# Trunk layer: gated linear attention, squared-ReLU MLP, gated embedding add, final norm

A Trainium2 kernel in Tile, and a series of changes to it. Each change is traced through the code, then its result is given.

The kernel runs one trunk layer on 512 tokens: gated linear attention head by head, an up projection in 32 groups, a down projection in five slices of 512-row chunks, and a final phase that gates and adds a projected embedding and normalises. The tensor engine multiplies float32r high and low parts in three products into PSUM, seven-product block multiplication serves most MLP groups, and the scalar and vector engines split operands and evacuate banks. Weights arrive on the sync queue, while residuals, hidden activations and the projected embedding pass through DRAM tiles, mostly on the gpsimd queue. Large operands share 34 "s" slots, weight staging uses "raw", "whi" and "wlo", loaded activations use two "ld" buffers, and PSUM has six "mm" and two "at" banks. The scheduler derives semaphores from tile accesses, and a tile waits for its slot while earlier tiles of its tag hold all of that tag's slots.

## The inputs

The reference program's inputs, by name, type and shape:

~~~text
x: float32 [1, 512, 2048]
p: float32 [1, 1, 512, 256]
norm_mix: float32 [1, 2048]
norm_mlp: float32 [1, 2048]
norm_ple: float32 [1, 2048]
norm_final: float32 [2048]
w_up: float32 [1, 2048, 8192]
w_down: float32 [1, 8192, 2048]
w_ple_proj: float32 [1, 256, 2048]
w_ple_gate: float32 [1, 2048, 2048]
gla_w_in: float32 [1, 2048, 6160]
gla_w_gk2: float32 [1, 16, 1024]
gla_b_gk: float32 [1, 1024]
gla_gn: float32 [1, 512]
gla_w_out: float32 [1, 2048, 2048]
hgrn_lb_logits: float32 [1, 2048]
hgrn_w_in: float32 [0, 2048, 8192]
hgrn_gn: float32 [0, 128]
hgrn_w_out: float32 [0, 2048, 2048]
ssm_w_in: float32 [0, 2048, 10304]
ssm_conv_w: float32 [0, 4, 6144]
ssm_conv_b: float32 [0, 6144]
ssm_dt_bias: float32 [0, 64]
ssm_a_log: float32 [0, 64]
ssm_d: float32 [0, 64]
ssm_norm: float32 [0, 4096]
ssm_w_out: float32 [0, 4096, 2048]
~~~

## The kernel

This version passes the check below. Parts that the changes do not touch are left out, as marked.

~~~python
from contextlib import ExitStack
import numpy as np
import concourse.bass as bass
import concourse.tile as tile
from concourse import mybir
from concourse._compat import with_exitstack
F32 = mybir.dt.float32
F32R = mybir.dt.float32r
U8 = mybir.dt.uint8
I32 = mybir.dt.int32
AF = mybir.ActivationFunctionType
ALU = mybir.AluOpType
P = 128
T = 512
D = 2048
DFF = 8192
NK = D // P
NTT = T // P
H = 4
DK = 256
DV = 512
RANK = 16
PLE = 256
EPS = 1e-6
QUARTERS = (16, 4, 1)
REGIONS = ((0, 96), (96, 160), (160, 192))
NKP = NK // 2
HT = T // 2
NG = DFF // 256
SLICES = (4, 3, 3, 3, 3)
PLAIN = (0, 3, 7)
_INS = [
    "x", "p", "norm_mix", "norm_mlp", "norm_ple", "norm_final", "w_up", "w_down",
    "w_ple_proj", "w_ple_gate", "gla_w_in", "gla_w_gk2", "gla_b_gk", "gla_gn", "gla_w_out",
]
def shape_constants():
    ident = np.eye(P, dtype=np.float32)
    restart = np.ones((P, T), np.float32)
    restart[:, ::P] = 0.0
    s = np.arange(P)[:, None]
    masks = []
    for h in QUARTERS:
        m = np.zeros((P, 2, 192), np.float32)
        for i, (a, b) in enumerate(REGIONS):
            blk = np.arange(b - a) // ((3 - i) * h)
            m[:, :, a:b] = ((s // (4 * h) == blk) & (s % (4 * h) // h == i))[:, None, :]
        masks.append(m.reshape(P, -1))
    masks.append(np.tile(np.eye(P, dtype=np.float32), (1, NTT)))
    return ident, restart, np.ascontiguousarray(np.concatenate(masks, axis=1))
@with_exitstack
def trunk_kernel(ctx, tc, a, out):
    nc = tc.nc
    const = ctx.enter_context(tc.tile_pool(name="const", bufs=1))
    wpool = ctx.enter_context(tc.tile_pool(name="wpool", bufs=1))
    spool = ctx.enter_context(tc.tile_pool(name="spool", bufs=34))
    small = ctx.enter_context(tc.tile_pool(name="small", bufs=8))
    scope = ExitStack()
    acon = scope.enter_context(tc.tile_pool(name="acon", bufs=1))
    apool = scope.enter_context(tc.tile_pool(name="apool", bufs=2))
    mm = ctx.enter_context(tc.tile_pool(name="mm", bufs=6, space=bass.MemoryType.PSUM))
    at = ctx.enter_context(tc.tile_pool(name="at", bufs=2, space=bass.MemoryType.PSUM))
    dram = ctx.enter_context(tc.tile_pool(name="dram", bufs=1, space=bass.MemoryType.DRAM))
    def slot(shape, name, dtype=F32):
        return spool.tile(shape, dtype, tag="s", name=name)
    def tiny(shape, name):
        return small.tile(shape, F32, tag="tiny", name=name)
    def bank(name):
        return mm.tile([P, 512], F32, tag="mm", name=name)
    def abank(name):
        return at.tile([P, 512], F32, tag="at", name=name)
    ident = const.tile([P, P], F32, name="ident")
    nc.sync.dma_start(ident, a["c_ident"])
    ones = const.tile([P, P], F32, name="ones")
    nc.vector.memset(ones, 1.0)
    VOFF = {}
    vcols = const.tile([P, 64], F32, name="vcols")
    off = 0
    for n in ("norm_mix", "norm_mlp", "norm_ple", "gla_b_gk", "gla_gn"):
        VOFF[n] = off
        off += a[n].shape[1] // P
    vrows = [const.tile([n, P], F32, name=f"vrows{b}") for b, n in enumerate((16, off - 16))]
    for n in VOFF:
        k = a[n].shape[1] // P
        eng, dst = (nc.scalar, vrows[0]) if n == "norm_mix" else (nc.gpsimd, vrows[1][VOFF[n] - 16:VOFF[n] - 16 + k, :])
        eng.dma_start(dst, a[n].rearrange("o (k p) -> (o k) p", p=P))
    def vec_columns(b):
        n, o = ((16, 0), (off - 16, 16))[b]
        ps = bank(f"ps_vec{b}")
        nc.tensor.transpose(out=ps[:, :n], in_=vrows[b], identity=ident[:n, :n])
        nc.vector.tensor_copy(vcols[:, o:o + n], ps[:, :n])
    def vec(n, k):
        return vcols[:, VOFF[n] + k:VOFF[n] + k + 1]
    restart = acon.tile([P, T], F32, name="restart")
    masks = acon.tile([P, 384 * len(QUARTERS) + T], U8, name="masks")
    att_diag = acon.tile([P, T], F32, name="att_diag")
    warm = bank("ps_warm")
    for _ in range(9):
        nc.tensor.matmul(warm[:, :P], lhsT=ones, rhs=ones, start=True, stop=True)
    xT_d = dram.tile([NK, P, T], F32, name="xT_d")
    gated_d = dram.tile([NK, P, T], F32, name="gated_d")
    h_d = dram.tile([NKP, P, 2, T], F32, name="h_d")
    z_d = dram.tile([NG, P, 2, T], F32, name="z_d")
    pp_d = dram.tile([NTT, P, D], F32, name="pp_d")
    wpool.tile([P, 2048], F32, tag="raw", name="raw_size", bufs=3)
    def wtile(shape, tag, name, dtype=F32):
        return wpool.tile(shape, dtype, tag=tag, name=name, bufs={"raw": 3, "whi": 4, "wlo": 4, "ld": 2}[tag])
    def load_w(src, shape, name):
        raw = wtile(shape, "raw", f"raw_{name}")
        nc.sync.dma_start(raw, src)
        hi = wtile(shape, "whi", f"whi_{name}", F32R)
        nc.scalar.copy(hi, raw)
        lo = wtile(shape, "wlo", f"wlo_{name}", F32R)
        nc.vector.tensor_tensor(out=lo, in0=raw, in1=hi.bitcast(F32), op=ALU.subtract)
        return hi, lo
    def w_rows(w, k0, nk, c0, nc_):
        return w[k0 * P:(k0 + nk) * P, c0:c0 + nc_].rearrange("(k p) c -> p k c", p=P)
    def mm3(ps, wa, wb, first, last):
        nc.tensor.matmul(ps, lhsT=wa[0], rhs=wb[0], start=first, stop=False)
        nc.tensor.matmul(ps, lhsT=wa[0], rhs=wb[1], start=False, stop=False)
        nc.tensor.matmul(ps, lhsT=wa[1], rhs=wb[0], start=False, stop=last)
    def hl(t):
        return t[:, 0, :], t[:, 1, :]
    def step(bg):
        if bg is not None:
            next(bg, None)
    def proj_a(w, k0, xs, c0, ncols, evac, bg=None, name="pa"):
        n = len(xs)
        for g in range(ncols // 256):
            pss = [bank(f"ps_{name}{g}_{i}") for i in range(2)]
            for k4 in range(n // 4):
                hi, lo = load_w(w_rows(w, k0 + 4 * k4, 4, c0 + 256 * g, 256), [P, 4, 256], f"{name}{g}_{k4}")
                for kk in range(4):
                    k = 4 * k4 + kk
                    for i in range(2):
                        s = slice(i * P, (i + 1) * P)
                        mm3(pss[i], (hi[:, kk, s], lo[:, kk, s]), hl(xs[k]), k == 0, k == n - 1)
                step(bg)
            for i in range(2):
                evac(2 * g + i, pss[i])
    def proj_b(w, xs, c0, evac, bg=None, name="pb"):
        n = len(xs)
        pss = [bank(f"ps_{name}_{t}") for t in range(NTT)]
        for k2 in range(n // 2):
            hi, lo = load_w(w_rows(w, 2 * k2, 2, c0, 512), [P, 2, 512], f"{name}_{k2}")
            for kk in range(2):
                k = 2 * k2 + kk
                for t in range(NTT):
                    s = slice(t * P, (t + 1) * P)
                    xh, xl = hl(xs[k])
                    mm3(pss[t], (xh[:, s], xl[:, s]), (hi[:, kk, :], lo[:, kk, :]), k == 0, k == n - 1)
            step(bg)
        for t in range(NTT):
            evac(t, pss[t])
    def rstd_of(ssum, n, w, name):
        ms = tiny([P, w], f"ms_{name}")
        nc.vector.tensor_scalar(out=ms, in0=ssum, scalar1=1.0 / n, scalar2=EPS, op0=ALU.mult, op1=ALU.add)
        hb = small.tile([P, w], I32, tag="tiny", name=f"hb_{name}")
        nc.vector.tensor_single_scalar(hb, ms.bitcast(I32), 1, op=ALU.arith_shift_right)
        y = tiny([P, w], f"y0_{name}")
        nc.vector.tensor_scalar(
            out=y.bitcast(I32), in0=hb, scalar1=-1.0, scalar2=float(0x5F3759DF), op0=ALU.mult, op1=ALU.add)
        for i in range(3):
            u = tiny([P, w], f"u{i}_{name}")
            nc.vector.tensor_tensor(out=u, in0=y, in1=y, op=ALU.mult)
            nc.vector.scalar_tensor_tensor(out=u, in0=ms, scalar=-0.5, in1=u, op0=ALU.mult, op1=ALU.mult)
            y2 = tiny([P, w], f"y{i + 1}_{name}")
            nc.vector.scalar_tensor_tensor(out=y2, in0=u, scalar=1.5, in1=y, op0=ALU.add, op1=ALU.mult)
            y = y2
        return y
    def token_sums(sq, name):
        ps = abank(f"ps_ts_{name}")
        for t in range(NTT):
            nc.tensor.matmul(ps[:, t:t + 1], lhsT=sq[:, t * P:(t + 1) * P], rhs=ones[:, :1], start=True, stop=True)
        return ps[:, :NTT]
    def bcast(r, dst, name):
        dg = slot([P, NTT, P], f"dg_{name}")
        nc.vector.tensor_tensor(
            out=dg, in0=ident.unsqueeze(1).broadcast_to([P, NTT, P]),
            in1=r.unsqueeze(2).broadcast_to([P, NTT, P]), op=ALU.mult)
        ps = abank(f"ps_bc_{name}")
        nc.tensor.matmul(ps, lhsT=ones, rhs=dg.rearrange("p a b -> p (a b)"), start=True, stop=True)
        nc.scalar.copy(dst, ps)
    x2 = a["x"].rearrange("o t d -> (o t) d")
    w_in = a["gla_w_in"].rearrange("o k c -> (o k) c")
    rb = const.tile([P, T], F32, name="rb")
    rtok = const.tile([P, NTT], F32, name="rtok")
    rinv = const.tile([P, NTT], F32, name="rinv")
    ssq = const.tile([P, 8, NTT], F32, name="ssq")
    X = [None] * NK
    def load(shape, name):
        return wtile(shape, "ld", name)
    xc = [None] * (NK // 2)
    def x_load(cc):
        xc[cc] = slot([P, NTT, 256], f"x_{cc}")
        nc.sync.dma_start(xc[cc], x2[:, cc * 256:(cc + 1) * 256].rearrange("(j p) c -> p j c", p=P))
# ... lines 196 to 211 left out
    def x_squares(cc):
        junk = slot([P, NTT, 256], f"xsq_{cc}")
        for j in range(NTT):
            nc.scalar.activation(
                out=junk[:, j, :], in_=xc[cc][:, j, :], func=AF.Square, accum_out=ssq[:, cc, j:j + 1])
# ... lines 217 to 221 left out
    def evac_q(h):
        q[h] = slot([P, 2, T], f"q_{h}")
        def f(i, ps):
            nc.vector.scalar_tensor_tensor(
                out=q[h][:, i, :], in0=ps, scalar=DK ** -0.5, in1=rb, op0=ALU.mult, op1=ALU.mult)
        return f
    def evac_k(h):
        k_[h] = slot([P, 2, T], f"k_{h}")
        def f(i, ps):
            nc.vector.tensor_tensor(out=k_[h][:, i, :], in0=ps, in1=rb, op=ALU.mult)
        return f
    ps_lr = bank("ps_lr")
    pss = [bank(f"ps_qk0_{i}") for i in range(4)]
    wqk = [None] * (NK // 4)
    def qk_weights(k4):
        wqk[k4] = [
            load_w(w_rows(w_in, 4 * k4, 4, 1024 * b, 256), [P, 4, 256], f"qk0_{b}_{k4}") for b in range(2)]
    def low_rank(k):
        wt = ws[k // 8][:, k % 8, :]
        if k:
            nc.tensor.matmul(ps_lr[:96, :], lhsT=wt[:, :96], rhs=X[k][:, 1, :], start=False, stop=False)
        nc.tensor.matmul(ps_lr, lhsT=wt, rhs=X[k][:, 0, :], start=k == 0, stop=k == NK - 1)
        if not k:
            nc.tensor.matmul(ps_lr[:96, :], lhsT=wt[:, :96], rhs=X[k][:, 1, :], start=False, stop=False)
# ... lines 246 to 312 left out
    L = slot([P, T], "L", F32R)
# ... lines 314 to 340 left out
    AH = [None] * 3
    def scores(h):
# ... lines 343 to 362 left out
        def put64():
            nc.vector.tensor_copy(
                att_diag.rearrange("p (j t) -> p j t", t=P)[:64, :, 64:],
                ps[:64, :256].rearrange("p (j t) -> p j t", t=64))
        def make(n):
# ... lines 368 to 379 left out
            qt = apool.tile([P, 2, NTT, 192], F32, tag="qt", name=f"qt_{h}_{n}")
            def region(i):
                a, b = REGIONS[i]
                return qt.rearrange("p d j x -> p (d j) x")[:, :, a:b].rearrange(
                    "p g (b f t) -> p g b f t", f=3 - i, t=n)
            def later(x, i):
                return x.rearrange("p d (g b f t) -> p (d g) b f t", g=NTT, f=4, t=n)[:, :, :, i + 1:, :]
# ... lines 387 to 394 left out
        def use(n, kt, qt):
            pss = [abank(f"ps_l{n}_{h}_{b}") for b in range(2)]
            for j in range(NTT):
                for d in range(2):
                    nc.tensor.matmul(
                        pss[j // 2][:, (j % 2) * 192:(j % 2 + 1) * 192], lhsT=kt[:, d, j * P:(j + 1) * P],
                        rhs=qt[:, d, j, :], start=d == 0, stop=d == 1)
            return pss
        def put(n, pss):
            m0 = 384 * QUARTERS.index(n)
            for b in range(2):
                for i, (x, y) in enumerate(REGIONS):
                    def cut(t):
                        return t.rearrange("p (g x) -> p g x", g=2)[:, :, x:y].rearrange(
                            "p g (b f t) -> p g b f t", f=3 - i, t=n)
                    nc.vector.copy_predicated(
                        out=att_diag[:, b * 256:(b + 1) * 256].rearrange(
                            "p (g b f t) -> p g b f t", g=2, f=4, t=n)[:, :, :, i + 1:, :],
                        mask=cut(masks[:, m0:m0 + 384]), data=cut(pss[b][:, :384]))
# ... lines 414 to 446 left out
        def off(dst, sj, t0, nt):
            for d in range(2):
                nc.tensor.matmul(
                    dst, lhsT=ek[:, d, sj * P:(sj + 1) * P], rhs=eq[:, d, t0 * P:(t0 + nt) * P],
                    start=d == 0, stop=d == 1)
# ... lines 452 to 473 left out
    G = [None] * H
    def evac_v(h):
        v[h] = [None] * NTT
        def f(t, ps):
            r = rtok[:, t:t + 1]
            if t == NTT - 1:
                vt = slot([P, DV], f"v_{h}_{t}")
                nc.scalar.activation(out=vt, in_=ps, func=AF.Copy, scale=r)
            else:
                vt = slot([P, 2, DV], f"v_{h}_{t}", F32R)
                nc.scalar.activation(out=vt[:, 0, :], in_=ps, func=AF.Copy, scale=r)
                nc.vector.scalar_tensor_tensor(
                    out=vt[:, 1, :], in0=ps, scalar=r, in1=vt[:, 0, :].bitcast(F32), op0=ALU.mult, op1=ALU.subtract)
            v[h][t] = vt
# ... lines 488 to 490 left out
        def f(i, ps):
            g = G[h][i // 2]
            nc.vector.tensor_tensor(out=g[:, i % 2, :], in0=ps, in1=rb, op=ALU.mult)
            if i % 2:
                sg = slot([P, 2, T], f"sg_{h}_{i // 2}")
                nc.scalar.activation(out=sg, in_=g, func=AF.Sigmoid)
                for b in range(2):
                    nc.vector.scalar_tensor_tensor(
                        out=g[:, b, :], in0=sg[:, b, :], scalar=vec("gla_gn", i - 1 + b), in1=g[:, b, :],
                        op0=ALU.mult, op1=ALU.mult)
        return f
    GH = [None] * NK
    def load_gated(i):
        raw = slot([P, T], f"gr_{i}")
        nc.gpsimd.dma_start(raw, gated_d[i])
        split_gated(i, raw)
    def split_gated(i, src):
        t = slot([P, 2, T], f"GH_{i}", F32R)
        nc.scalar.copy(t[:, 0, :], src)
        nc.vector.tensor_tensor(out=t[:, 1, :], in0=src, in1=t[:, 0, :].bitcast(F32), op=ALU.subtract)
        GH[i] = t
    def outputs(h):
        acc = slot([P, T], f"oacc_{h}")
        ys = [slot([P, 2, T], f"y_{h}_{b}") for b in range(2)]
        for i in range(4):
            ps = bank(f"ps_o{h}_{i}")
            s = slice(i * P, (i + 1) * P)
            for j in range(3):
                mm3(ps[:, j * P:], (v[h][j][:, 0, s], v[h][j][:, 1, s]), hl(AH[j]), j == 0, False)
            nc.tensor.matmul(ps[:, 3 * P:], lhsT=v[h][3][:, s], rhs=att_diag[:, 3 * P:], start=False, stop=True)
            if i == 0:
                nc.scalar.activation(out=acc, in_=ps, func=AF.Square)
            else:
                sq = slot([P, T], f"osq_{h}_{i}")
                nc.scalar.activation(out=sq, in_=ps, func=AF.Square)
                nc.vector.tensor_tensor(out=acc, in0=acc, in1=sq, op=ALU.add)
            nc.vector.tensor_tensor(out=ys[i // 2][:, i % 2, :], in0=ps, in1=G[h][i // 2][:, i % 2, :], op=ALU.mult)
            yield
# ... lines 529 to 533 left out
        for i in range(4):
            y = ys[i // 2][:, i % 2, :]
            nc.vector.tensor_tensor(out=y, in0=y, in1=ro, op=ALU.mult)
            if h < H - 1:
                nc.gpsimd.dma_start(gated_d[4 * h + i], y)
            else:
                split_gated(4 * h + i, y)
        yield
    def chain(*gens):
        for g in gens:
            if g is not None:
                yield from g
    def drain(g):
        for _ in g:
            pass
    for h in range(H):
        if h:
# ... lines 551 to 554 left out
            bg = scores(h)
        else:
            bg = chain(decay(h), scores(h))
        proj_b(w_in, X, 2048 + 512 * h, evac_v(h), bg, f"v{h}")
# ... lines 559 to 562 left out
        load_gated(i)
        step(bg)
    drain(bg)
    scope.close()
    mpool = ctx.enter_context(tc.tile_pool(name="mpool", bufs=1))
    def spare_tile(shape, name):
        return mpool.tile(shape, F32, tag="d", name=name)
    def temp(name):
        return spare_tile([P, T], name)
    def wide(name):
        return mpool.tile([P, 8, HT], F32, tag="w", name=name)
    acc2 = mpool.tile([P, T], F32, tag="acc2", name="acc2")
    def add_squares(src, name, first):
        if first:
            nc.scalar.activation(out=acc2, in_=src, func=AF.Square)
        else:
            sq = temp(f"sq_{name}")
            nc.scalar.activation(out=sq, in_=src, func=AF.Square)
            nc.vector.tensor_tensor(out=acc2, in0=acc2, in1=sq, op=ALU.add)
    S3, S1, R2, R4, A11, A12, A22 = range(7)
    spare = {}
    def operand_slots(kp, name):
        sums_ = [slot([P, 4, HT], f"{name}S{p}_{kp}", F32R) for p in range(2)]
        if kp % 2 == 0:
            b_ = [slot([P, 4, HT], f"{name}A{p}_{kp}", F32R) for p in range(2)]
            spare[name] = b_
            runs = [[(0, 3, b_[p][:, 0:3, :])] for p in range(2)]
        else:
            e = slot([P, 4, HT], f"{name}A_{kp}", F32R)
            b_ = spare[name]
# ... lines 593 to 598 left out
    def operands(kp, u, d, name):
        sums_, runs, ops = operand_slots(kp, name)
        ub = u.rearrange("p k (h t) -> p (k h) t", h=2)
        nc.vector.tensor_tensor(out=d[:, 0:2, :], in0=ub[:, 0:2, :], in1=ub[:, 1:4:2, :], op=ALU.subtract)
        nc.vector.tensor_tensor(out=d[:, 2, :], in0=ub[:, 0, :], in1=d[:, 1, :], op=ALU.subtract)
        nc.vector.tensor_tensor(out=d[:, 3, :], in0=ub[:, 2, :], in1=d[:, 2, :], op=ALU.subtract)
        nc.scalar.copy(sums_[0], d)
        nc.vector.tensor_tensor(out=sums_[1], in0=d, in1=sums_[0].bitcast(F32), op=ALU.subtract)
        for (o, n, hi), (_, _, lo) in zip(*runs):
            for first, m, blk in ((0, 1, 0), (1, 1, 2), (2, 1, 3)) if n < 3 else ((0, 1, 0), (1, 2, 2)):
                if not o <= first < o + n:
                    continue
                src = ub[:, blk:blk + m, :]
                f = first - o
                nc.scalar.copy(hi[:, f:f + m, :], src)
                nc.vector.tensor_tensor(
                    out=lo[:, f:f + m, :], in0=src, in1=hi[:, f:f + m, :].bitcast(F32), op=ALU.subtract)
        return ops
    late = {}
    XOPS = [None] * NKP
    def evac_out(i, ps):
        kp = i // 2
        if i % 2 == 0:
            late["x"] = load([P, 2, T], f"xres_{kp}")
            nc.gpsimd.dma_start(late["x"], xT_d[i:i + 2].rearrange("k p t -> p k t"))
            if kp == 5:
                late["s"] = wtile([P, 2, 2, T], "raw", "u_late")
            if kp in (5, 6):
                late["u"] = late["s"][:, kp - 5, :, :]
            else:
                late["w"] = wide(f"u_{kp}")
                late["u"] = late["w"][:, 0:4, :].rearrange("p (a h) t -> p a (h t)", a=2)
            late[kp] = late["u"]
        h = late["x"][:, i % 2, :]
        nc.vector.tensor_tensor(out=h, in0=ps, in1=h, op=ALU.add)
        nc.vector.scalar_tensor_tensor(
            out=late["u"][:, i % 2, :], in0=h, scalar=vec("norm_mlp", i), in1=rb, op0=ALU.mult, op1=ALU.mult)
        add_squares(h, f"mlp_{i}", i == 0)
        if i % 2:
            nc.gpsimd.dma_start(h_d[kp], late["x"])
            if kp < 5:
                XOPS[kp] = operands(kp, late["u"], late["w"][:, 4:8, :], "X")
    w_out = a["gla_w_out"].rearrange("o k c -> (o k) c")
    proj_a(w_out, 0, GH, 0, D, evac_out, None, "wo")
    for kp in (5, 6, 7):
        XOPS[kp] = operands(kp, late[kp], late["w"][:, 4:8, :], "X")
    f2 = mpool.tile([P, T], F32, tag="f2", name="f2")
    g2 = mpool.tile([P, T], F32, tag="g2", name="g2")
    def rest_of_scale():
        ssum = token_sums(acc2, "mlp")
        ms = tiny([P, NTT], "ms2")
        nc.vector.tensor_scalar(out=ms, in0=ssum, scalar1=1.0 / D, scalar2=EPS, op0=ALU.mult, op1=ALU.add)
        r = rstd_of(ssum, D, NTT, "mlp")
        f = tiny([P, NTT], "f")
        nc.vector.tensor_tensor(out=f, in0=r, in1=rinv, op=ALU.mult)
        ft = tiny([P, NTT], "ft")
        nc.vector.tensor_tensor(out=ft, in0=f, in1=f, op=ALU.mult)
        bcast(ft, f2, "f2")
        gi_ = tiny([P, NTT], "gi")
        nc.vector.tensor_tensor(out=gi_, in0=ms, in1=r, op=ALU.mult)
        nc.vector.tensor_tensor(out=gi_, in0=gi_, in1=rtok, op=ALU.mult)
        gt = tiny([P, NTT], "gt")
        nc.vector.tensor_tensor(out=gt, in0=gi_, in1=gi_, op=ALU.mult)
        bcast(gt, g2, "g2")
    w_up = a["w_up"].rearrange("o k c -> (o k) c")
    w_dn = a["w_down"].rearrange("o k c -> (o k) c")
    B11, T1, T3, B22, B21, T2, T4 = range(1, 8)
    PRODUCTS = ((A11, B11), (R2, T2), (S3, T3), (S1, T1), (A12, B21), (R4, B22), (A22, T4))
    BANK = ((0, 0), (0, 1), (1, 0), (1, 1), (2, 0), (2, 1), (3, 0))
    def group_banks(g, name):
        out_ = []
        for b in range(4):
            pool, tag = (at, "at") if g % 2 and b > 1 else (mm, "mm")
            out_.append(pool.tile([P, 2, HT], F32, tag=tag, name=f"ps_{name}_{b}"))
        return out_
    def chunk_sums(w, k4, g, name):
        raw = wtile([P, 2, 8, P], "raw", f"raw_{name}")
        rows = raw.rearrange("p q (k b n) c -> p (q k) b (n c)", k=2, b=2)
        nc.sync.dma_start(rows[:, :, 0, :], w_rows(w, 4 * k4, 4, 256 * g, 256))
        tc.keep_in_program_order(nc.vector.tensor_tensor(
            out=raw[:, :, 2:4, :], in0=raw[:, :, 1:5:3, :], in1=raw[:, :, 0:1, :].broadcast_to([P, 2, 2, P]),
            op=ALU.add))
        nc.vector.tensor_tensor(out=raw[:, :, 6, :], in0=raw[:, :, 2, :], in1=raw[:, :, 4, :], op=ALU.add)
        nc.vector.tensor_tensor(out=raw[:, :, 7, :], in0=raw[:, :, 6, :], in1=raw[:, :, 5, :], op=ALU.add)
        return raw
    def chunk(ps, raw, k4, xops, first, last, name):
        for q_ in range(2):
            hi = wtile([P, 8, P], "whi", f"whi_{name}_{q_}", F32R)
            nc.scalar.copy(hi[:, 1:8, :], raw[:, q_, 1:8, :])
            lo = wtile([P, 8, P], "wlo", f"wlo_{name}_{q_}", F32R)
            nc.vector.tensor_tensor(
                out=lo[:, 1:8, :], in0=raw[:, q_, 1:8, :], in1=hi[:, 1:8, :].bitcast(F32), op=ALU.subtract)
            for n, (xa, wb) in enumerate(PRODUCTS):
                b, half = BANK[n]
                xh, xl = xops[2 * k4 + q_][xa]
                dst = ps[b][:, half, :]
                nc.tensor.matmul(
                    dst, lhsT=hi[:, wb, :], rhs=xh, start=first and q_ == 0 and half == 0, stop=False)
                nc.tensor.matmul(dst, lhsT=hi[:, wb, :], rhs=xl, start=False, stop=False)
                nc.tensor.matmul(
                    dst, lhsT=lo[:, wb, :], rhs=xh, start=False, stop=last and q_ == 1 and (b == 3 or half == 1))
    def combine(ps, name):
        e = wide(f"e_{name}")
        nc.scalar.copy(e[:, 4, :], ps[0][:, 0, :])
        nc.vector.tensor_tensor(out=e[:, 7, :], in0=ps[0][:, 1, :], in1=e[:, 4, :], op=ALU.subtract)
        nc.vector.tensor_tensor(out=e[:, 6, :], in0=e[:, 7, :], in1=ps[1][:, 0, :], op=ALU.subtract)
        nc.vector.tensor_tensor(
            out=e[:, 3:6:2, :], in0=ps[1][:, 1:2, :].broadcast_to([P, 2, HT]), in1=e[:, 6:8, :], op=ALU.add)
        nc.vector.tensor_tensor(out=e[:, 0:3:2, :], in0=ps[2], in1=e[:, 4:6, :], op=ALU.add)
        nc.vector.tensor_tensor(out=e[:, 1, :], in0=ps[3][:, 0, :], in1=e[:, 6, :], op=ALU.subtract)
        return e[:, 0:4, :].rearrange("p (f h) t -> p f (h t)", f=2)
    def hidden(g, ps):
        z = combine(ps, f"up{g}")
        nc.scalar.activation(out=z, in_=z, func=AF.Relu)
        nc.scalar.activation(out=z, in_=z, func=AF.Square)
        for f in range(2):
            nc.gpsimd.dma_start(z_d[g, :, f, :], z[:, 1 - f, :])
    def residual_in(s_, g):
        hs = load([P, 2, T], f"h_{s_}_{g}")
        nc.gpsimd.dma_start(hs, h_d[g])
        if s_ == 0:
            nc.vector.tensor_tensor(out=hs, in0=hs, in1=g2.unsqueeze(1).broadcast_to([P, 2, T]), op=ALU.mult)
        return hs
    def residual_out(s_, g, hs):
        if s_ == len(SLICES) - 1:
            nc.vector.tensor_tensor(out=hs, in0=hs, in1=f2.unsqueeze(1).broadcast_to([P, 2, T]), op=ALU.mult)
        nc.gpsimd.dma_start(h_d[g], hs)
    def add_slice(s_, g, ps):
        z = combine(ps, f"dn{s_}_{g}")
        hs = residual_in(s_, g)
        for f in range(2):
            nc.vector.tensor_tensor(out=hs[:, f, :], in0=hs[:, f, :], in1=z[:, 1 - f, :], op=ALU.add)
        residual_out(s_, g, hs)
    ZOPS = [None] * NG
    ZH = [None] * (2 * NG)
    def hidden_operands(kp, u, d):
        ub = u.rearrange("p k (h t) -> p (k h) t", h=2)
        uh, ul, dh, dl = (slot([P, 4, HT], f"Z{n}_{kp}", F32R) for n in ("h", "l", "dh", "dl"))
        nc.scalar.copy(uh, ub)
        nc.vector.tensor_tensor(out=d[:, 0:2, :], in0=ub[:, 0:2, :], in1=ub[:, 1:4:2, :], op=ALU.subtract)
        nc.vector.tensor_tensor(out=d[:, 2, :], in0=ub[:, 0, :], in1=d[:, 1, :], op=ALU.subtract)
        nc.vector.tensor_tensor(out=d[:, 3, :], in0=ub[:, 2, :], in1=d[:, 2, :], op=ALU.subtract)
        nc.scalar.copy(dh, d)
        nc.vector.tensor_tensor(out=ul, in0=ub, in1=uh.bitcast(F32), op=ALU.subtract)
        nc.vector.tensor_tensor(out=dl, in0=d, in1=dh.bitcast(F32), op=ALU.subtract)
        ZOPS[kp] = [(dh[:, o, :], dl[:, o, :]) for o in range(4)] + [(uh[:, o, :], ul[:, o, :]) for o in (0, 2, 3)]
        for k in range(2):
            ZH[2 * kp + k] = [t[:, 2 * k:2 * k + 2, :].rearrange("p h t -> p (h t)") for t in (uh, ul)]
    def plain_chunk(ps, k4, g, first, last, name):
        hi, lo = load_w(w_rows(w_dn, 4 * k4, 4, 256 * g, 256), [P, 4, 256], name)
        for kk in range(4):
            for i in range(2):
                s = slice(i * P, (i + 1) * P)
                mm3(ps[i], (hi[:, kk, s], lo[:, kk, s]), ZH[4 * k4 + kk], first and kk == 0, last and kk == 3)
    def add_plain(s_, g, ps):
        hs = residual_in(s_, g)
        for i in range(2):
            nc.vector.tensor_tensor(out=hs[:, i, :], in0=hs[:, i, :], in1=ps[i], op=ALU.add)
        residual_out(s_, g, hs)
    built = [0]
    def build(kc):
        for kp in (2 * kc, 2 * kc + 1):
            u = load([P, 2, T], f"z_{kp}")
            nc.gpsimd.dma_start(u, z_d[kp])
            d = spare_tile([P, 4, HT], f"zd_{kp}")
            hidden_operands(kp, u, d)
    def build_to(n):
        while built[0] < min(n, NG // 2):
            build(built[0])
            built[0] += 1
    todo = []
    def flush():
        while todo:
            todo.pop(0)()
    w_pp = a["w_ple_proj"].rearrange("o k c -> (o k) c")
    PT = []
    def embedding():
        p_raw = slot([P, NTT, PLE], "p_raw")
        nc.gpsimd.dma_start(p_raw, a["p"].rearrange("l o (j p) c -> p (l o j) c", p=P))
        for k in range(PLE // P):
            ps = bank(f"ps_pT{k}")
            for j in range(NTT):
                nc.tensor.transpose(
                    out=ps[:, j * P:(j + 1) * P], in_=p_raw[:, j, k * P:(k + 1) * P], identity=ident)
            t = slot([P, 2, T], f"PT_{k}", F32R)
            nc.scalar.copy(t[:, 0, :], ps)
            nc.vector.tensor_tensor(out=t[:, 1, :], in0=ps, in1=t[:, 0, :].bitcast(F32), op=ALU.subtract)
            PT.append(t)
    def project_embedding(gi):
        hi, lo = load_w(w_rows(w_pp, 0, 2, 512 * gi, 512), [P, 2, 512], f"wp{gi}")
        for t2 in range(NTT // 2):
            o = wtile([P, 2, 512], "raw", f"pp_{gi}_{t2}")
            for t in range(2):
                ts_ = slice((2 * t2 + t) * P, (2 * t2 + t + 1) * P)
                ps = bank(f"ps_ple{gi}_{t2}_{t}")
                for k in range(2):
                    mm3(ps, (PT[k][:, 0, ts_], PT[k][:, 1, ts_]), (hi[:, k, :], lo[:, k, :]), k == 0, k == 1)
                nc.scalar.copy(o[:, t, :], ps)
            nc.scalar.dma_start(
                pp_d[2 * t2:2 * t2 + 2, :, 512 * gi:512 * gi + 512].rearrange("t p c -> p t c"), o)
    work = []
    for g in range(NG):
        for k4 in range(NK // 4):
            work.append((0, g, k4, k4 == 0, k4 == NK // 4 - 1))
    c0 = 0
    for s_, nc_ in enumerate(SLICES):
        for g in range(NKP):
            for j in range(nc_):
                work.append((1 + s_, g, c0 + j, j == 0, j == nc_ - 1))
        c0 += nc_
    def raw_of(n):
        if n >= len(work):
            return None
        stage, g, k4, _, _ = work[n]
        if stage == 0:
            return chunk_sums(w_up, k4, g, f"up{g}_{k4}")
        if g not in PLAIN:
            return chunk_sums(w_dn, k4, g, f"dn{g}_{k4}")
    raw_next = raw_of(0)
    ps = None
    for n, (stage, g, k4, first, last) in enumerate(work):
        raw, raw_next = raw_next, raw_of(n + 1)
        s_ = stage - 1
        if stage == 0:
            name = f"up{g}"
            if first:
                ps = group_banks(g, name)
            chunk(ps, raw, k4, XOPS, first, last, f"{name}_{k4}")
            if g == 0 and k4 == 2:
                rest_of_scale()
            if g == NG - 1 and k4 == 0:
                embedding()
        else:
            end = sum(SLICES[:stage])
            if s_ == 0 and g == 0 and first:
                for i in range(4):
                    build_to(i // 2 + 1)
                    project_embedding(i)
            if g == 0:
                build_to(k4 + 1)
            name = f"d{s_}_{g}"
            if g in PLAIN:
                if first:
                    ps = [bank(f"ps_{name}_{i}") for i in range(2)]
                plain_chunk(ps, k4, g, first, last, f"{name}_{k4}")
            else:
                if first:
                    ps = group_banks(g not in (1, 5), name)
                chunk(ps, raw, k4, ZOPS, first, last, f"{name}_{k4}")
            if g == 2 and last and 8 * (SLICES[s_] + 1) <= 34:
                build_to(end + 1)
        if todo and not first:
            flush()
        if last:
            if stage == 0:
                todo.append(lambda g=g, ps=ps: hidden(g, ps))
            else:
                todo.append(lambda s_=s_, g=g, ps=ps: (add_plain if g in PLAIN else add_slice)(s_, g, ps))
    flush()
    turn = [0]
    def temp(name):
        turn[0] += 1
        return spare_tile([P, T], name) if turn[0] % 2 else mpool.tile([P, T], F32, tag="w", name=name)
    U = [None] * NK
    h1 = [None] * NKP
    r3 = const.tile([P, NTT], F32, name="r3")
    acc2 = mpool.tile([P, T], F32, tag="acc2", name="acc3")
    def h_of(i):
        return h1[i // 2][:, i % 2, :]
    def residual(kp):
        h1[kp] = slot([P, 2, T], f"hf_{kp}")
        nc.gpsimd.dma_start(h1[kp], h_d[kp])
        for i in (2 * kp, 2 * kp + 1):
            t = slot([P, 2, T], f"U_{i}", F32R)
            nc.scalar.activation(out=t[:, 0, :], in_=h_of(i), func=AF.Copy, scale=vec("norm_ple", i))
            nc.vector.scalar_tensor_tensor(
                out=t[:, 1, :], in0=h_of(i), scalar=vec("norm_ple", i), in1=t[:, 0, :].bitcast(F32),
                op0=ALU.mult, op1=ALU.subtract)
            U[i] = t
            if i == 0:
                nc.scalar.activation(out=acc2, in_=h_of(i), func=AF.Square)
            else:
                sq = temp(f"sq_ple_{i}")
                nc.scalar.activation(out=sq, in_=h_of(i), func=AF.Square)
                nc.vector.tensor_tensor(out=acc2, in0=acc2, in1=sq, op=ALU.add)
    nf = [slot([P, 1024], f"nf_{b}") for b in range(2)]
    for b in range(2):
        nc.gpsimd.dma_start(
            nf[b], a["norm_final"][b * 1024:(b + 1) * 1024].rearrange("(o d) -> o d", o=1).broadcast_to([P, 1024]))
    w_pg = a["w_ple_gate"].rearrange("o k c -> (o k) c")
    hn = [[slot([P, 1024], f"hn_{t}_{b}") for b in range(2)] for t in range(NTT)]
    ssf = const.tile([P, NTT, 5], F32, name="ssf")
    GROUPS = ((0, 512), (512, 512), (1024, 512), (1536, 256), (1792, 256))
    def embed(t, gi):
        c0, w = GROUPS[gi]
        ts_ = slice(t * P, (t + 1) * P)
        pp = load([P, w], f"ppr{t}_{gi}")
        tc.keep_in_program_order(nc.gpsimd.dma_start(pp, pp_d[t, :, c0:c0 + w]))
        ph = abank(f"ps_h{t}_{gi}")
        for j in range(w // P):
            nc.tensor.transpose(out=ph[:, j * P:(j + 1) * P], in_=h_of(c0 // P + j)[:, ts_], identity=ident)
        return pp, ph[:, :w]
    def finish(t, gi, psg, pp, ph):
        c0, w = GROUPS[gi]
        sg = temp(f"gate{t}_{gi}")
        nc.scalar.activation(out=sg[:, :w], in_=psg[:, :w], func=AF.Sigmoid, scale=r3[:, t:t + 1])
        nc.vector.tensor_tensor(out=sg[:, :w], in0=sg[:, :w], in1=pp, op=ALU.mult)
        d = hn[t][c0 // 1024][:, c0 % 1024:c0 % 1024 + w]
        nc.vector.tensor_tensor(out=d, in0=sg[:, :w], in1=ph, op=ALU.add)
        nc.scalar.activation(out=sg[:, :w], in_=d, func=AF.Square, accum_out=ssf[:, t, gi:gi + 1])
        nc.vector.tensor_tensor(out=d, in0=d, in1=nf[c0 // 1024][:, c0 % 1024:c0 % 1024 + w], op=ALU.mult)
    for gi, (c0, w) in enumerate(GROUPS):
        nk = 1024 // w
        if gi < len(GROUPS) - 1:
            pss = [bank(f"ps_g{gi}_{t}") for t in range(NTT)]
            for kb in range(NK // nk):
                if gi == 0:
                    residual(kb)
                hi, lo = load_w(w_rows(w_pg, nk * kb, nk, c0, w), [P, nk, w], f"wg{gi}_{kb}")
                for kk in range(nk):
                    k = nk * kb + kk
                    for t in range(NTT):
                        s = slice(t * P, (t + 1) * P)
                        mm3(pss[t][:, :w], (U[k][:, 0, s], U[k][:, 1, s]), (hi[:, kk, :], lo[:, kk, :]),
                            k == 0, k == NK - 1)
            if gi == 0:
                nc.vector.tensor_copy(r3, rstd_of(token_sums(acc2, "ple"), D, NTT, "ple"))
            for t in range(NTT):
                finish(t, gi, pss[t], *embed(t, gi))
        else:
            wl = [load_w(w_rows(w_pg, nk * kb, nk, c0, w), [P, nk, w], f"wg{gi}_{kb}") for kb in range(NK // nk)]
            for t in range(NTT):
                s = slice(t * P, (t + 1) * P)
                pp, ph = embed(t, gi)
                ps = bank(f"ps_g{gi}_{t}")
                for k in range(NK):
                    hi, lo = wl[k // nk]
                    mm3(ps[:, :w], (U[k][:, 0, s], U[k][:, 1, s]), (hi[:, k % nk, :], lo[:, k % nk, :]),
                        k == 0, k == NK - 1)
                finish(t, gi, ps, pp, ph)
                ssum = tiny([P, 1], f"ssf_{t}")
                nc.vector.tensor_reduce(out=ssum, in_=ssf[:, t:t + 1, :], axis=mybir.AxisListType.X, op=ALU.add)
                r = rstd_of(ssum, D, 1, f"f{t}")
                for b in range(4):
                    d = hn[t][b // 2][:, (b % 2) * 512:(b % 2 + 1) * 512]
                    if b % 2:
                        nc.scalar.activation(out=d, in_=d, func=AF.Copy, scale=r)
                    else:
                        nc.vector.tensor_scalar_mul(d, d, r)
                    nc.sync.dma_start(out[t * P:(t + 1) * P, b * 512:(b + 1) * 512], d)
def kernel(**inputs):
    import concourse.bacc as _bacc
# ... lines 951 to 954 left out
    def give(name, arr):
        arr = np.ascontiguousarray(arr)
        arrays[f"in_{name}"] = arr
        aps[name] = nc.dram_tensor(
            f"in_{name}", arr.shape, mybir.dt.from_np(arr.dtype), kind="ExternalInput").ap()
    for name in _INS:
        give(name, inputs[name])
    for name, arr in zip(("c_ident", "c_restart", "c_masks"), shape_constants()):
        give(name, arr)
    out = nc.dram_tensor("out_0", (T, D), F32, kind="ExternalOutput").ap()
# ... lines 965 to 969 left out
~~~

## The check

Each version is built for the chip and then run in the instruction-level simulator with its race detector on. The run must end, and the outputs must be finite and agree with the reference within bounds. A version can fail by a data race (a PSUM bank conflict among them), a semaphore race, a deadlock, NaN or inf, wrong values, a read of memory that it has not written, or a refusal by the build. The simulator fills memory that was never written with NaN and refuses most reads of bytes that still belong to an earlier tile. Tile gives a tile its slot at its first write; tiles of one tag take their slots in the order in which the code first writes them, while other ready work may be reordered; a deadlock over slots is found when the kernel is built.

## Change 1, to the kernel above

~~~diff
--- before.py
+++ after.py
@@ -845,7 +845,7 @@
                 if first:
                     ps = group_banks(g not in (1, 5), name)
                 chunk(ps, raw, k4, ZOPS, first, last, f"{name}_{k4}")
-            if g == 2 and last and 8 * (SLICES[s_] + 1) <= 34:
+            if g == 2 and last:
                 build_to(end + 1)
         if todo and not first:
             flush()
@@ -893,7 +893,7 @@
         c0, w = GROUPS[gi]
         ts_ = slice(t * P, (t + 1) * P)
         pp = load([P, w], f"ppr{t}_{gi}")
-        tc.keep_in_program_order(nc.gpsimd.dma_start(pp, pp_d[t, :, c0:c0 + w]))
+        nc.gpsimd.dma_start(pp, pp_d[t, :, c0:c0 + w])
         ph = abank(f"ps_h{t}_{gi}")
         for j in range(w // P):
             nc.tensor.transpose(out=ph[:, j * P:(j + 1) * P], in_=h_of(c0 // P + j)[:, ts_], identity=ident)
~~~

The change drops the `8 * (SLICES[s_] + 1) <= 34` condition on `build_to(end + 1)` and takes `tc.keep_in_program_order` off the `pp_d` load in `embed`. Two things are to be checked: whether the operands that `build_to(end + 1)` writes in each slice can get "s" slots while `ld` tiles still turn over, and whether the unpinned load into `pp` keeps a workable order on the gpsimd queue.

Slice 0 has `SLICES[0]` = 4 chunks. `build` writes eight "s" tiles per chunk, so 32 of the 34 slots hold operands that groups 6 and 7 read last. After group 2, `build_to(end + 1)` starts chunk 4: `z_8` and `z_9` take both `ld` buffers, `Zh_8` and `Zdh_8` the last two slots, and `Zl_8` needs a thirty-fifth. Without it `z_8` is not fully read, and `zd_8` keeps the one "d" slot that `z_9` needs.

Group 2's `residual_in` then finds no `ld` buffer. Its add cannot read `e_dn0_2`, which keeps the one "w" slot from group 4's `combine`; group 3's `add_plain` waits for `ld` too. Groups 3 and 4 keep 2 + 2 of six "mm" banks and group 5 needs four. Groups 6 and 7 come after it in "mm" order, so no "s" slot returns and the circle closes.

The load into `pp` depends on the tracked stores to `pp_d` and takes `ld` in code order, so its order is workable; it lies behind the circle.

Verdict: it deadlocks.

Result: the version deadlocked.

~~~text
DeadlockException: Deadlock detected!
Tile Zl_8_14263 (needed by I-14271, InstTensorTensor from kernel.py::742) is waiting for a slot of tag 's' of pool 'spool' (bufs=34); all of that tag's slots are held by Zdh_0_13384, Zdh_1_13398, Zdh_2_13496, Zdh_3_13510, Zdh_4_13681, Zdh_5_13695, Zdh_6_13744, Zdh_7_13758, Zdh_8_14264, Zdl_0_13385, Zdl_1_13399, Zdl_2_13497, Zdl_3_13511, Zdl_4_13682, Zdl_5_13696, Zdl_6_13745, Zdl_7_13759, Zh_0_13382, Zh_1_13396, Zh_2_13494, Zh_3_13508, Zh_4_13679, Zh_5_13693, Zh_6_13742, Zh_7_13756, Zh_8_14262, Zl_0_13383, Zl_1_13397, Zl_2_13495, Zl_3_13509, Zl_4_13680, Zl_5_13694, Zl_6_13743, Zl_7_13757.
Tile h_0_2_14356 (needed by I-14357, InstDMACopy from kernel.py::718) is waiting for a slot of tag 'ld' of pool 'wpool' (bufs=2); all of that tag's slots are held by z_8_14259, z_9_14273.
[cut]
~~~

## Change 2, to the kernel above

~~~diff
--- before.py
+++ after.py
@@ -100,7 +100,6 @@
     gated_d = dram.tile([NK, P, T], F32, name="gated_d")
     h_d = dram.tile([NKP, P, 2, T], F32, name="h_d")
     z_d = dram.tile([NG, P, 2, T], F32, name="z_d")
-    pp_d = dram.tile([NTT, P, D], F32, name="pp_d")
     wpool.tile([P, 2048], F32, tag="raw", name="raw_size", bufs=3)
     def wtile(shape, tag, name, dtype=F32):
         return wpool.tile(shape, dtype, tag=tag, name=name, bufs={"raw": 3, "whi": 4, "wlo": 4, "ld": 2}[tag])
@@ -770,32 +769,6 @@
     def flush():
         while todo:
             todo.pop(0)()
-    w_pp = a["w_ple_proj"].rearrange("o k c -> (o k) c")
-    PT = []
-    def embedding():
-        p_raw = slot([P, NTT, PLE], "p_raw")
-        nc.gpsimd.dma_start(p_raw, a["p"].rearrange("l o (j p) c -> p (l o j) c", p=P))
-        for k in range(PLE // P):
-            ps = bank(f"ps_pT{k}")
-            for j in range(NTT):
-                nc.tensor.transpose(
-                    out=ps[:, j * P:(j + 1) * P], in_=p_raw[:, j, k * P:(k + 1) * P], identity=ident)
-            t = slot([P, 2, T], f"PT_{k}", F32R)
-            nc.scalar.copy(t[:, 0, :], ps)
-            nc.vector.tensor_tensor(out=t[:, 1, :], in0=ps, in1=t[:, 0, :].bitcast(F32), op=ALU.subtract)
-            PT.append(t)
-    def project_embedding(gi):
-        hi, lo = load_w(w_rows(w_pp, 0, 2, 512 * gi, 512), [P, 2, 512], f"wp{gi}")
-        for t2 in range(NTT // 2):
-            o = wtile([P, 2, 512], "raw", f"pp_{gi}_{t2}")
-            for t in range(2):
-                ts_ = slice((2 * t2 + t) * P, (2 * t2 + t + 1) * P)
-                ps = bank(f"ps_ple{gi}_{t2}_{t}")
-                for k in range(2):
-                    mm3(ps, (PT[k][:, 0, ts_], PT[k][:, 1, ts_]), (hi[:, k, :], lo[:, k, :]), k == 0, k == 1)
-                nc.scalar.copy(o[:, t, :], ps)
-            nc.scalar.dma_start(
-                pp_d[2 * t2:2 * t2 + 2, :, 512 * gi:512 * gi + 512].rearrange("t p c -> p t c"), o)
     work = []
     for g in range(NG):
         for k4 in range(NK // 4):
@@ -826,14 +799,8 @@
             chunk(ps, raw, k4, XOPS, first, last, f"{name}_{k4}")
             if g == 0 and k4 == 2:
                 rest_of_scale()
-            if g == NG - 1 and k4 == 0:
-                embedding()
         else:
             end = sum(SLICES[:stage])
-            if s_ == 0 and g == 0 and first:
-                for i in range(4):
-                    build_to(i // 2 + 1)
-                    project_embedding(i)
             if g == 0:
                 build_to(k4 + 1)
             name = f"d{s_}_{g}"
@@ -845,7 +812,7 @@
                 if first:
                     ps = group_banks(g not in (1, 5), name)
                 chunk(ps, raw, k4, ZOPS, first, last, f"{name}_{k4}")
-            if g == 2 and last and 8 * (SLICES[s_] + 1) <= 34:
+            if g == 2 and last:
                 build_to(end + 1)
         if todo and not first:
             flush()
@@ -881,23 +848,44 @@
                 sq = temp(f"sq_ple_{i}")
                 nc.scalar.activation(out=sq, in_=h_of(i), func=AF.Square)
                 nc.vector.tensor_tensor(out=acc2, in0=acc2, in1=sq, op=ALU.add)
+    p_raw = slot([P, NTT, PLE], "p_raw")
+    nc.gpsimd.dma_start(p_raw, a["p"].rearrange("l o (j p) c -> p (l o j) c", p=P))
+    PT = []
+    for k in range(PLE // P):
+        ps = abank(f"ps_pT{k}")
+        for j in range(NTT):
+            nc.tensor.transpose(out=ps[:, j * P:(j + 1) * P], in_=p_raw[:, j, k * P:(k + 1) * P], identity=ident)
+        t = slot([P, 2, T], f"PT_{k}", F32R)
+        nc.scalar.copy(t[:, 0, :], ps)
+        nc.vector.tensor_tensor(out=t[:, 1, :], in0=ps, in1=t[:, 0, :].bitcast(F32), op=ALU.subtract)
+        PT.append(t)
     nf = [slot([P, 1024], f"nf_{b}") for b in range(2)]
     for b in range(2):
         nc.gpsimd.dma_start(
             nf[b], a["norm_final"][b * 1024:(b + 1) * 1024].rearrange("(o d) -> o d", o=1).broadcast_to([P, 1024]))
+    w_pp = a["w_ple_proj"].rearrange("o k c -> (o k) c")
     w_pg = a["w_ple_gate"].rearrange("o k c -> (o k) c")
     hn = [[slot([P, 1024], f"hn_{t}_{b}") for b in range(2)] for t in range(NTT)]
     ssf = const.tile([P, NTT, 5], F32, name="ssf")
     GROUPS = ((0, 512), (512, 512), (1024, 512), (1536, 256), (1792, 256))
-    def embed(t, gi):
+    def embed_weights(c0, w, gi):
+        raw = load([P, 2, w], f"raw_wp{gi}")
+        nc.sync.dma_start(raw, w_rows(w_pp, 0, 2, c0, w))
+        hi = slot([P, 2, w], f"wph{gi}", F32R)
+        nc.scalar.copy(hi, raw)
+        lo = slot([P, 2, w], f"wpl{gi}", F32R)
+        nc.vector.tensor_tensor(out=lo, in0=raw, in1=hi.bitcast(F32), op=ALU.subtract)
+        return hi, lo
+    def embed(t, gi, wp):
         c0, w = GROUPS[gi]
         ts_ = slice(t * P, (t + 1) * P)
-        pp = load([P, w], f"ppr{t}_{gi}")
-        tc.keep_in_program_order(nc.gpsimd.dma_start(pp, pp_d[t, :, c0:c0 + w]))
-        ph = abank(f"ps_h{t}_{gi}")
+        pp = abank(f"ps_ple{t}_{gi}")
+        ph = abank(f"ps_h{t}_{gi}") if w == 512 else pp[:, w:]
+        for k in range(2):
+            mm3(pp[:, :w], (PT[k][:, 0, ts_], PT[k][:, 1, ts_]), (wp[0][:, k, :], wp[1][:, k, :]), k == 0, k == 1)
         for j in range(w // P):
             nc.tensor.transpose(out=ph[:, j * P:(j + 1) * P], in_=h_of(c0 // P + j)[:, ts_], identity=ident)
-        return pp, ph[:, :w]
+        return pp[:, :w], ph[:, :w]
     def finish(t, gi, psg, pp, ph):
         c0, w = GROUPS[gi]
         sg = temp(f"gate{t}_{gi}")
@@ -909,6 +897,7 @@
         nc.vector.tensor_tensor(out=d, in0=d, in1=nf[c0 // 1024][:, c0 % 1024:c0 % 1024 + w], op=ALU.mult)
     for gi, (c0, w) in enumerate(GROUPS):
         nk = 1024 // w
+        wp = embed_weights(c0, w, gi)
         if gi < len(GROUPS) - 1:
             pss = [bank(f"ps_g{gi}_{t}") for t in range(NTT)]
             for kb in range(NK // nk):
@@ -924,12 +913,12 @@
             if gi == 0:
                 nc.vector.tensor_copy(r3, rstd_of(token_sums(acc2, "ple"), D, NTT, "ple"))
             for t in range(NTT):
-                finish(t, gi, pss[t], *embed(t, gi))
+                finish(t, gi, pss[t], *embed(t, gi, wp))
         else:
             wl = [load_w(w_rows(w_pg, nk * kb, nk, c0, w), [P, nk, w], f"wg{gi}_{kb}") for kb in range(NK // nk)]
             for t in range(NTT):
                 s = slice(t * P, (t + 1) * P)
-                pp, ph = embed(t, gi)
+                pp, ph = embed(t, gi, wp)
                 ps = bank(f"ps_g{gi}_{t}")
                 for k in range(NK):
                     hi, lo = wl[k // nk]
~~~

The change removes `pp_d` and its two functions, computes the embedding projection in PSUM inside `embed`, and drops the slot condition on `build_to(end + 1)`. Two things are to be checked: whether the 34 "s" slots cover the final phase with `PT`, `wph` and `wpl` added, and whether the unconditional `build_to(end + 1)` can obtain its "s" slots in every slice of `SLICES`.

The final phase holds two `PT`, two `nf`, one group's `wph` and `wpl`, eight `hf_` and sixteen `U_` tiles: 30. Group 0 of `GROUPS` adds four `hn_` tiles, making 34. `embed` for each 512-column group is the last reader of two `hf_` tiles, so at group 2 four remain; `nf_0`, last read in group 1, is free too, and eight `hn_` tiles make 33. That fits.

`SLICES[0]` is 4, and eight operand tiles per chunk hold 32 "s" slots until groups 6 and 7 have read them. After group 2, `build_to(end + 1)` puts `z_8` and `z_9` into both `ld` buffers and gives `Zh_8` and `Zdh_8` the last two slots. `Zl_8` gets none, so `z_8` stays, and `zd_8` keeps the one "d" slot from `z_9`.

Group 2's `residual_in` therefore waits for `ld`, `e_dn0_2` keeps the one "w" slot from group 4's `combine`, and group 3's `add_plain` waits for `ld`. Groups 3 and 4 keep four of six "mm" banks, group 5 needs four, and groups 6 and 7 follow it. No slot returns: a deadlock.

Verdict: it deadlocks.

Result: the version deadlocked.

~~~text
DeadlockException: Deadlock detected!
Tile h_0_2_14169 (needed by I-14170, InstDMACopy from kernel.py::717) is waiting for a slot of tag 'ld' of pool 'wpool' (bufs=2); all of that tag's slots are held by z_8_14072, z_9_14086.
Tile Zl_8_14076 (needed by I-14084, InstTensorTensor from kernel.py::741) is waiting for a slot of tag 's' of pool 'spool' (bufs=34); all of that tag's slots are held by Zdh_0_13365, Zdh_1_13379, Zdh_2_13425, Zdh_3_13439, Zdh_4_13494, Zdh_5_13508, Zdh_6_13557, Zdh_7_13571, Zdh_8_14077, Zdl_0_13366, Zdl_1_13380, Zdl_2_13426, Zdl_3_13440, Zdl_4_13495, Zdl_5_13509, Zdl_6_13558, Zdl_7_13572, Zh_0_13363, Zh_1_13377, Zh_2_13423, Zh_3_13437, Zh_4_13492, Zh_5_13506, Zh_6_13555, Zh_7_13569, Zh_8_14075, Zl_0_13364, Zl_1_13378, Zl_2_13424, Zl_3_13438, Zl_4_13493, Zl_5_13507, Zl_6_13556, Zl_7_13570.
[cut]
~~~

## Change 3, to the kernel above

~~~diff
--- before.py
+++ after.py
@@ -787,14 +787,14 @@
     def project_embedding(gi):
         hi, lo = load_w(w_rows(w_pp, 0, 2, 512 * gi, 512), [P, 2, 512], f"wp{gi}")
         for t2 in range(NTT // 2):
-            o = wtile([P, 2, 512], "raw", f"pp_{gi}_{t2}")
+            o = load([P, 2, 512], f"pp_{gi}_{t2}")
             for t in range(2):
                 ts_ = slice((2 * t2 + t) * P, (2 * t2 + t + 1) * P)
                 ps = bank(f"ps_ple{gi}_{t2}_{t}")
                 for k in range(2):
                     mm3(ps, (PT[k][:, 0, ts_], PT[k][:, 1, ts_]), (hi[:, k, :], lo[:, k, :]), k == 0, k == 1)
                 nc.scalar.copy(o[:, t, :], ps)
-            nc.scalar.dma_start(
+            nc.gpsimd.dma_start(
                 pp_d[2 * t2:2 * t2 + 2, :, 512 * gi:512 * gi + 512].rearrange("t p c -> p t c"), o)
     work = []
     for g in range(NG):
~~~

The change stages the projected embedding in an `ld` tile instead of a `raw` tile and stores it to `pp_d` from the gpsimd queue instead of the scalar queue. Two things are to be checked: whether the two `ld` buffers can alternate between `build`'s `z_` loads and the `pp_` tiles without a circular wait, and whether every store to `pp_d` completes before `embed` reads it.

The `project_embedding` loop writes `ld` tiles in the order `z_0`, `z_1`, four `pp_` tiles, `z_2`, `z_3`, four `pp_` tiles. A `z_` tile is released when `hidden_operands` has read it, which needs "s" slots: once group 31, written before, has released the `X` operands, two `PT` tiles and sixteen operand tiles are 18 of 34. A `pp_` tile is released when its own store has read it, and the store needs two `nc.scalar.copy` results. Those need `PT`, the `wp` weights and one "mm" bank at a time, while group 31 keeps only two of six. Each release thus rests on work written before the tile that waits, and no circle forms.

Eight stores, two per 512 columns and two values of `t` each, cover all of `pp_d`. Each load `pp_d[t, :, c0:c0 + w]` lies inside one such block, and the scheduler tracks this read after write on the DRAM tile and waits on the store's semaphore. The Trainium skill, page "DMA: Bandwidth & Descriptors", states that a shared queue does not order a read behind an earlier write, while the full completion count does. That count orders each load behind its stores.

Verdict: it passes the check.

Result: the version passed the check.

## Change 4, on top of change 3

~~~diff
--- before.py
+++ after.py
@@ -845,7 +845,7 @@
                 if first:
                     ps = group_banks(g not in (1, 5), name)
                 chunk(ps, raw, k4, ZOPS, first, last, f"{name}_{k4}")
-            if g == 2 and last and 8 * (SLICES[s_] + 1) <= 34:
+            if g == 2 and last:
                 build_to(end + 1)
         if todo and not first:
             flush()
~~~

The change drops the `8 * (SLICES[s_] + 1) <= 34` condition, so `build_to(end + 1)` runs after group 2 of every slice. Two things are to be checked: whether `residual_in` can still get an `ld` buffer while the `z_` tiles of the early build hold theirs, and whether the "s" slots that build needs become free without waiting on work behind it.

Tag "ld" has two buffers. In slice 0, with `SLICES[0]` = 4, `build_to(5)` after group 2 writes `z_8` and `z_9` into them, and group 2's `add_slice`, appended to `todo` afterwards, writes `h_0_2` third. `z_8` is released only after `out=ul, in0=ub`. `z_9` cannot be fully read while `zd_8` holds the one "d" slot, and `zd_8` waits for `dl`, written after `ul`. So `residual_in` waits for a slot for `Zl_8`.

Four chunks of eight tiles hold 32 of 34 "s" slots, and `Zh_8` and `Zdh_8` take the other two. `Zl_8` needs one of the 32, whose last readers are the matmuls of groups 6 and 7, behind the build.

Those groups in turn wait for `h_0_2`. Until its add runs, `e_dn0_2` fills the one "w" slot, so group 4's `combine` keeps two "mm" banks occupied; group 3's `add_plain`, next in line for `ld`, keeps two more. Group 5 needs four of six and has two, and groups 6 and 7 take "mm" banks after it. The circle is closed.

Verdict: it deadlocks.

Result: the version deadlocked.

~~~text
DeadlockException: Deadlock detected!
Tile h_0_2_14356 (needed by I-14357, InstDMACopy from kernel.py::718) is waiting for a slot of tag 'ld' of pool 'wpool' (bufs=2); all of that tag's slots are held by z_8_14259, z_9_14273.
Tile Zl_8_14263 (needed by I-14271, InstTensorTensor from kernel.py::742) is waiting for a slot of tag 's' of pool 'spool' (bufs=34); all of that tag's slots are held by Zdh_0_13384, Zdh_1_13398, Zdh_2_13496, Zdh_3_13510, Zdh_4_13681, Zdh_5_13695, Zdh_6_13744, Zdh_7_13758, Zdh_8_14264, Zdl_0_13385, Zdl_1_13399, Zdl_2_13497, Zdl_3_13511, Zdl_4_13682, Zdl_5_13696, Zdl_6_13745, Zdl_7_13759, Zh_0_13382, Zh_1_13396, Zh_2_13494, Zh_3_13508, Zh_4_13679, Zh_5_13693, Zh_6_13742, Zh_7_13756, Zh_8_14262, Zl_0_13383, Zl_1_13397, Zl_2_13495, Zl_3_13509, Zl_4_13680, Zl_5_13694, Zl_6_13743, Zl_7_13757.
[cut]
~~~

## Change 5, to the kernel above

~~~diff
--- before.py
+++ after.py
@@ -893,7 +893,7 @@
         c0, w = GROUPS[gi]
         ts_ = slice(t * P, (t + 1) * P)
         pp = load([P, w], f"ppr{t}_{gi}")
-        tc.keep_in_program_order(nc.gpsimd.dma_start(pp, pp_d[t, :, c0:c0 + w]))
+        nc.gpsimd.dma_start(pp, pp_d[t, :, c0:c0 + w])
         ph = abank(f"ps_h{t}_{gi}")
         for j in range(w // P):
             nc.tensor.transpose(out=ph[:, j * P:(j + 1) * P], in_=h_of(c0 // P + j)[:, ts_], identity=ident)
~~~

The change takes `tc.keep_in_program_order` off the DMA that loads `pp` from `pp_d` in `embed`, leaving the load itself as it was. Two things are to be checked: whether each `pp` load still follows the `project_embedding` stores to the same part of `pp_d`, and whether the load, free to move, can take its `ld` slot without blocking gpsimd transfers that it depends on.

`pp_d` is a DRAM tile written only by the `nc.scalar.dma_start` in `project_embedding`: eight stores, two per 512 columns, in slice 0. Each load `pp_d[t, :, c0:c0 + w]` reads inside one of those blocks, groups 3 and 4 sharing the last 512 columns. The scheduler records this read after write and makes the load wait on the store's completion semaphore, with or without the pin. The Trainium skill, page "DMA: Bandwidth & Descriptors", states that the full count means the data has landed. Each load still follows its stores.

`ld` tiles are first written in code order, so `ppr0_0` and `ppr1_0` take the buffers of the last two `hs` tiles, each given only after the `h_d[g]` store that reads it last has been placed on gpsimd. `ppr2_0` needs the buffer of `ppr0_0`, released by the multiply in `finish`. That multiply follows the sigmoid of `pss[0]`, which follows all eight `nc.gpsimd.dma_start(h1[kp], h_d[kp])` loads. The slot is given only after these have been placed, so they stand ahead on gpsimd. A load that moves can block none of the transfers it waits for.

Verdict: it passes the check.

Result: the version passed the check.
